# A change to a kernel

A Trainium2 kernel in raw Bass. Each change is traced through the code before it is run; then its result is given, and at the end why.

## The inputs

From the reference program:

~~~python
D_MODEL = 1024
BATCH = 1
SEQ = 1024
DEPTH = 1
DEC_BATCH = 1
DEC_SEQ = 32
PAST_LEN = 128
CHUNK = 64
D_POOL = 512
N_POOL_GROUPS = 4
POOL_GROUP = D_POOL // N_POOL_GROUPS
POOL_WINDOWS = (2, 4, 8, 16)
POOL_HIST = max(POOL_WINDOWS) - 1
D_CONV = 512
CONV_WIDTH = 31
CONV_HIST = CONV_WIDTH - 1
N_EXPERT_GROUPS = 4
EXPERTS_PER_GROUP = 8
TOP_K_INNER = 2
D_EXPERT = 256
IN_COLS = D_POOL + 2 * D_CONV + 2 * D_MODEL
RMS_EPS = 1e-6
LN_EPS = 1e-5
kernel_name = "gated_pool_conformer_hiermoe_stream"
_drawn_inputs = setup_inputs
def setup_inputs(seed: int = 0) -> dict:
    key = jax.random.key(seed)
    ks = jax.random.split(key, 24)
    n = lambda k, s, sc: jax.random.normal(k, s, jnp.float32) * sc
    G, E, F = N_EXPERT_GROUPS, EXPERTS_PER_GROUP, D_EXPERT
    return {
        'x_prompt': n(ks[0], (BATCH, SEQ, D_MODEL), 1.0),
        'x_sample': n(ks[1], (DEC_BATCH, DEC_SEQ, D_MODEL), 1.0),
        'state_pool': n(ks[2], (DEPTH, DEC_BATCH, POOL_HIST, D_POOL), 1.0),
        'state_conv': n(ks[3], (DEPTH, DEC_BATCH, CONV_HIST, D_CONV), 0.5),
        'g_mix': 1.0 + n(ks[4], (DEPTH, D_MODEL), 0.05),
        'w_in': n(ks[5], (DEPTH, D_MODEL, IN_COLS), D_MODEL ** -0.5),
        'w_pool_grp': n(ks[6], (DEPTH, N_POOL_GROUPS, POOL_GROUP, POOL_GROUP), POOL_GROUP ** -0.5),
        'pool_scale': 1.0 + n(ks[7], (DEPTH, D_POOL), 0.1),
        'w_pool_out': n(ks[8], (DEPTH, D_POOL, D_MODEL), D_POOL ** -0.5),
        'w_dw': n(ks[9], (DEPTH, CONV_WIDTH, D_CONV), CONV_WIDTH ** -0.5),
        'b_dw': n(ks[10], (DEPTH, D_CONV), 0.02),
        'ln_g': 1.0 + n(ks[11], (DEPTH, D_CONV), 0.05),
        'ln_b': n(ks[12], (DEPTH, D_CONV), 0.02),
        'w_conv_out': n(ks[13], (DEPTH, D_CONV, D_MODEL), D_CONV ** -0.5),
        'w_out': n(ks[14], (DEPTH, D_MODEL, D_MODEL), D_MODEL ** -0.5),
        'g_ffn': 1.0 + n(ks[15], (DEPTH, D_MODEL), 0.05),
        'w_rg': n(ks[16], (DEPTH, D_MODEL, G), D_MODEL ** -0.5),
        'b_rg': n(ks[17], (DEPTH, G), 0.01),
        'w_re': n(ks[18], (DEPTH, D_MODEL, G * E), D_MODEL ** -0.5),
        'b_re': n(ks[19], (DEPTH, G * E), 0.01),
        'w_gate': n(ks[20], (DEPTH, G, E, D_MODEL, F), D_MODEL ** -0.5),
        'w_up': n(ks[21], (DEPTH, G, E, D_MODEL, F), D_MODEL ** -0.5),
        'w_down': n(ks[22], (DEPTH, G, E, F, D_MODEL), F ** -0.5),
        'g_final': 1.0 + n(ks[23], (D_MODEL,), 0.05),
    }
def setup_inputs(seed=0):
    import zlib
    import numpy as np
    out = dict(_drawn_inputs(seed))
    spreads = {}
    factors = {'ln_b': 4.574, 'b_re': 3.455, 'b_rg': 5.94}
    for name, (base, spread) in spreads.items():
        noise = np.random.default_rng([zlib.crc32(name.encode()), seed]).standard_normal(out[name].shape)
        drawn = base * np.exp(spread * noise) if base else spread * noise
        out[name] = __import__('jax').numpy.asarray(drawn.astype(out[name].dtype))
    for name, factor in factors.items():
        out[name] = (out[name] * factor).astype(out[name].dtype)
    return out
~~~

## The kernel

This version passes the check below. Parts that the changes do not touch are left out, as marked.

~~~python
from contextlib import ExitStack
import concourse.bass as bass
from concourse import mybir
ACT = mybir.ActivationFunctionType
ALU = mybir.AluOpType
AX = mybir.AxisListType
F32 = mybir.dt.float32
F32R = mybir.dt.float32r
BF16 = mybir.dt.bfloat16
U32 = mybir.dt.uint32
I32 = mybir.dt.int32
P = 128
D = 1024
KD = D // P
# ... lines 15 to 17 left out
T = SEQ + DEC
TILES = (T + P - 1) // P
LAST = T - (TILES - 1) * P
# ... lines 21 to 25 left out
GR = D_POOL // P
# ... lines 27 to 32 left out
G = 4
E = 8
GE = G * E
F = 256
KF = F // P
NR = G + GE
CAP = 104
# ... lines 40 to 45 stand in the diff
WIDE = max(b - a for a, b in BATCHES)
RMS_EPS = 1e-6
LN_EPS = 1e-5
def build(nc, I, O):
    with ExitStack() as ctx:
        def sem(name):
            return ctx.enter_context(nc.semaphore(name))
        cursor = [16512]
        def region(nbytes):
            o = cursor[0]
            cursor[0] += (nbytes + 31) // 32 * 32
            assert cursor[0] <= 229344, cursor
            return o
        def at(name, shape, dt, offset):
            return nc.alloc_sbuf_tensor_at(name, shape, dt, offset=offset)
# ... lines 61 to 69 left out
        r_yp = region(2 * GR * T * 4)
        r_w = region(6 * KD * P * 4)
        r_s = region(2 * T * 4)
# ... lines 73 to 76 left out
        U = at("U", [P, GR, UW], F32, r_m)
        C = at("C", [P, GR, CWID], F32, r_uv)
        V = at("V", [P, GR, VW], F32, r_uv + GR * UW * 4)
        xs = at("xs", [P, XS, D], F32, r_yp)
        xn = at("xn", [P, XN, D], F32, r_yp + XS * D * 4)
        g_mix_b = at("g_mix_b", [P, D], F32, r_yp + (XS + XN) * D * 4)
        squares = at("squares", [P, D], F32, r_s)
        first_root = at("first_root", [P, 1], F32, r_s + 2 * D * 4)
        r_x = r_m + 30304
        W_AT = [(r_w + s * 4096, r_w + 12288 + s * 4096) for s in range(3)] + [(r_x, r_s + 4096)]
        w_raw = [at(f"w_raw{s}", [P, KD, P], F32, a) for s, (a, b) in enumerate(W_AT)]
        w_lo = [at(f"w_lo{s}", [P, KD, P], F32R, a) for s, (a, b) in enumerate(W_AT)]
        w_hi = [at(f"w_hi{s}", [P, KD, P], F32R, b) for s, (a, b) in enumerate(W_AT)]
# ... lines 90 to 106 left out
        S = at("S", [P, 2, T], F32, r_s)
# ... lines 108 to 118 left out
        ident = small("ident", [P, P])
# ... lines 120 to 135 left out
        def const(name, shape, dt=F32, start=None):
            if start is not None:
                cur[0] = start
            n = 2 if dt is BF16 else 4
# ... lines 140 to 157 left out
        assert cur[0] <= r_wo + 4096
        N9 = [P, TILES]
        m1 = const("m1", N9, start=r_s + 8192)
# ... lines 161 to 163 left out
        assert cur[0] <= r_s + 8448
        tg = const("tg", [P, WIDE, G], start=r_w + 23104)
# ... lines 166 to 172 left out
        assert cur[0] <= r_w + 24576
        Ek = const("Ek", [P, 2, TILES, GE], start=r_yp + 28320)
        A = const("A", [P, TILES, GE], BF16)
        tmp = const("tmp", [P, 2, WIDE, GE])
        assert cur[0] <= r_yp + 32768
        slot_f = const("slot_f", [P, CAP], start=r_yp + 32768)
        rank = const("rank", [P, 2, TILES])
        gmax = const("gmax", N9)
        dg = const("dg", [P, TILES, G])
        zsum = const("zsum", N9)
        ex = const("ex", N9)
        den = const("den", N9)
        ge8 = const("ge8", [P, PASSES - 1])
        assert cur[0] <= r_yp + 33792
        slot_rows = const("slot_rows", [P, 2, TILES, 2, GE], BF16, start=r_uv + 32768)
        assert cur[0] <= r_yp
        w_off = [r_yp, r_h, r_h + 24576, r_uv]
        wgu = [at(f"wgu{u}", [P, 2, KD, F], F32, w_off[u]) for u in range(WB)]
# ... lines 191 to 202 stand in the diff
        yy = at("yy", [P, TILES, 2, D], F32, r_uv)
        assert r_uv + TILES * 2 * D * 4 <= r_w + 24576
        wts = const("wts", [P, TILES, 2], start=r_h + 65536)
        g_idx = const("g_idx", [P, GE])
        wrap = const("wrap", [P, GE])
# ... lines 208 to 212 left out
        assert cur[0] <= r_m
        g_fin_b = at("g_fin_b", [P, D], F32, r_w + 16384)
        sq3 = at("sq3", [P, 2, D], F32, r_s)
# ... lines 216 to 218 left out
        ps = ctx.enter_context(nc.psum_tensor("ps", [P, 8, 512], F32))
# ... lines 220 to 281 left out
        s_h2st = [sem("s_h2st0"), sem("s_h2st1")]
        s_h2T = sem("s_h2T")
        s_h2c = sem("s_h2c")
        s_lg = sem("s_lg")
        s_rt = sem("s_rt")
        s_ra = sem("s_ra")
        s_re = sem("s_re")
        s_cum = sem("s_cum")
        s_rk = sem("s_rk")
        s_cnt = sem("s_cnt")
# ... lines 292 to 301 left out
        s_prep = sem("s_prep")
        s_tx = sem("s_tx")
        s_xtA = sem("s_xtA")
        s_xtD = sem("s_xtD")
        s_gu = sem("s_gu")
        s_sg = sem("s_sg")
        s_act = sem("s_act")
        s_prod = sem("s_prod")
        s_athi = sem("s_athi")
        s_dnhi = sem("s_dnhi")
        s_dnlo = sem("s_dnlo")
        s_down = sem("s_down")
# ... lines 314 to 322 left out
        s_yend = sem("s_yend")
        s_ps = sem("s_ps")
        s_fa = sem("s_fa")
        s_fo = sem("s_fo")
# ... lines 327 to 332 stand in the diff
        w_in_v = I["w_in"][0].rearrange("(k p) m -> p k m", p=P)
        xp = I["x_prompt"][0]
        block = ctx.enter_context(nc.Block())
        def x_rows(t):
            return (xp[t * P:(t + 1) * P, :], P) if t < TILES - 1 else (I["x_sample"][0], LAST)
        def wait(eng, s, v):
            if not isinstance(v, int) or v > 0:
                eng.wait_ge(s, v)
# ... lines 341 to 357 left out
        def last(i, u):
            return isinstance(i, int) and i == GE // WB - 1 and u == WB - 1
# ... lines 360 to 383 left out
        AT_PANEL = {p: m for m, p in enumerate(PANELS)}
# ... lines 385 to 393 left out
        EV_A = {p: i + 1 for i, p in enumerate(ev_A)}
        EV_D = {p: i + 1 for i, p in enumerate(ev_D)}
# ... lines 396 to 418 left out
        w_po_v = I["w_pool_out"][0].rearrange("(k p) m -> p k m", p=P)
        w_co_v = I["w_conv_out"][0].rearrange("(k p) m -> p k m", p=P)
        w_out_v = I["w_out"][0].rearrange("(k p) m -> p k m", p=P)
        TAIL = [TILES - 1] + list(range(TILES - 1))
        LN_PIECES = [(a, min(LN_W, CWID - a)) for a in range(0, CWID, LN_W)]
# ... lines 424 to 430 stand in the diff
        def _(sp):
            def panel_load(m):
                s, K = slot_of(m), depth(m)
                if m > FIRST:
# ... lines 435 to 438 left out
            def residual_load(n):
                h, t = divmod(n, TILES)
                src, rows = x_rows(t)
                sp.dma_start(xr[0:rows, n % 2, :], src[:, h * 512:(h + 1) * 512]).then_inc(s_xr[n % 2], 16)
            for t in range(TILES):
                src, n = x_rows(t)
                if t >= XS:
                    sp.wait_ge(s_xn, t - XS + 1)
                sp.dma_start(xs[0:n, t % XS, :], src).then_inc(s_x[t % XS], 16)
                if t == 0:
                    sp.dma_start(g_mix_b[:], I["g_mix"][0].partition_broadcast(P)).then_inc(s_const, 16)
                if t in (2, 3, 4):
                    panel_load(t - 2)
                if t == 5:
                    for q, v in enumerate(("b_dw", "ln_g", "ln_b", "pool_scale")):
                        sp.dma_start(vec_in[q * GR:(q + 1) * GR, :],
                                     I[v][0].rearrange("(g p) -> g p", p=P)).then_inc(s_hist, 16)
                    sp.dma_start(hist_in[:, 2, :], I["w_dw"][0]).then_inc(s_hist, 16)
                    sp.dma_start(hist_in[0:PH, 0, :], I["state_pool"][0, 0]).then_inc(s_hist, 16)
                    sp.dma_start(hist_in[0:HIST, 1, :], I["state_conv"][0, 0]).then_inc(s_hist, 16)
                if t == 6:
                    panel_load(3)
            sp.dma_start(grp_raw[:], I["w_pool_grp"][0].rearrange("g c d -> c g d")).then_inc(s_grpw, 16)
# ... lines 462 to 486 left out
            sp.dma_start(g_ffn_b[:], I["g_ffn"][0].partition_broadcast(P)).then_inc(s_rc, 16)
            sp.dma_start(g_col[:], I["g_ffn"][0].rearrange("(p c) -> p c", p=P)).then_inc(s_rc, 16)
            sp.dma_start(w_r[:, :, 0:G], I["w_rg"][0].rearrange("(p c) g -> p c g", p=P)).then_inc(s_rc, 16)
            sp.dma_start(w_r[:, :, G:NR], I["w_re"][0].rearrange("(p c) g -> p c g", p=P)).then_inc(s_rc, 16)
            sp.dma_start(b_r[:, 0:G], I["b_rg"][0].partition_broadcast(P)).then_inc(s_rc, 16)
            sp.dma_start(b_r[:, G:NR], I["b_re"][0].partition_broadcast(P)).then_inc(s_rc, 16)
            def h2_store(t):
# ... lines 494 to 498 left out
                sp.dma_start(H2[t * P:t * P + n, :], h2[0:n, t % 2, :]).then_inc(s_h2st[t % 2], 16)
            def store(i, t):
                n = P if t < TILES - 1 else LAST
                dst = O["y_prompt"][0, t * P:(t + 1) * P, :] if t < TILES - 1 else O["y_sample"][0]
                sp.wait_ge(s_fo, i + 1)
# ... lines 504 to 517 stand in the diff
                    sp.wait_ge(s_res, n - 1)
                    residual_load(n)
                if h == 1 and t >= 2:
                    h2_store(t - 2)
                    if t % 2 == 0:
# ... lines 523 to 536 left out
            sp.dma_start(g_fin_b[:], I["g_final"].partition_broadcast(P)).then_inc(s_gfin, 16)
# ... lines 538 to 552 left out
            for i, t in enumerate(TAIL):
# ... lines 554 to 557 left out
        def _(pool):
            pool.memset(ident[:], 0.0).then_inc(s_zero, 1)
            pool.wait_ge(s_zero, 1)
            pool.affine_select(out=ident[:], in_=ident[:], compare_op=ALU.not_equal, fill=1.0,
# ... lines 562 to 595 left out
            pool.wait_ge(s_h2st[0], 16 * (TILES // 2))
            for h in range(2):
                pool.wait_ge(s_res, (h + 1) * TILES)
                cols = slice(h * 512, (h + 1) * 512)
                pool.tensor_tensor(h2[0:LAST, 0, :].rearrange("r (c p) -> r p c", c=KD)[:, h * 64:(h + 1) * 64, :],
                                   x1[0:LAST, TILES - 1, cols].rearrange("r (p c) -> r p c", c=KD),
                                   g_ffn_b[0:LAST, cols].rearrange("r (p c) -> r p c", c=KD), ALU.mult).then_inc(s_xg8, 1)
            pool.wait_ge(s_o, 2 * TILES)
            pool.memset(X[:], 0.0).then_inc(s_ct, 1)
            pool.wait_ge(s_h2st[0], 16 * ((TILES + 1) // 2))
            pool.wait_ge(s_h2st[1], 16 * (TILES // 2))
# ... lines 607 to 638 left out
        def _(act):
# ... lines 640 to 645 left out
            def split_hi(m):
                s, K = slot_of(m), depth(m)
                act.wait_ge(s_w[s], 16 * load_count(m))
                act.activation(w_hi[s][:, 0:K], w_raw[s][:, 0:K], ACT.Copy).then_inc(s_whi, 1)
# ... lines 650 to 680 left out
            act.activation(grp_hi[:], grp_raw[:], ACT.Copy).then_inc(s_grphi, 1)
# ... lines 682 to 684 left out
            def diff_hi(n):
                g = GR - 1 - n
                act.wait_ge(s_diff, n + 1)
                act.activation(d_hi[:, g, :], diff[:], ACT.Copy).then_inc(s_dhi, 1)
# ... lines 689 to 693 left out
            def gate(m, c, dst):
                act.wait_ge(s_mm, mm_count(m, c))
                act.activation(dst[:, c * CH:(c + 1) * CH], ps[:, bank_of(m, c), 0:CH], ACT.Sigmoid).then_inc(s_evA, 1)
# ... lines 697 to 712 left out
            def ln_square(p):
                a, w = LN_PIECES[p]
                act.wait_ge(s_cen, p + 1)
                wait(act, s_var, p)
                act.activation(ln_sq[:, :, 0:w], C[:, :, a:a + w], ACT.Square).then_inc(s_csq, 1)
            def ln_root(p):
                w = LN_PIECES[p][1]
                act.wait_ge(s_var, p + 1)
                wait(act, s_norm, p)
# ... lines 722 to 731 left out
            def m_hi(j):
                act.wait_ge(s_madd, 3 * (j + 1))
                act.activation(h_hi[:, j, :], M[:, j, :], ACT.Copy).then_inc(s_mhi, 1)
            def wo_split_hi(h, q):
                act.wait_ge(s_wo[h][q], 16)
                act.activation(wo_hi[h][q][:], wo_raw[h][q][:], ACT.Copy).then_inc(s_wohi, 1)
# ... lines 738 to 783 left out
            for c in range(CHUNKS):
                act.wait_ge(s_madd, 3 * (KD - 1) + c + 1)
                act.activation(h_hi[:, KD - 1, c * CH:(c + 1) * CH], M[:, KD - 1, c * CH:(c + 1) * CH], ACT.Copy).then_inc(s_mhi, 1)
# ... lines 787 to 790 left out
            def h2_turned(t):
                n = P if t < TILES - 1 else LAST
                act.wait_ge(s_h2T, t + 1)
                wait(act, s_lg, t - 1)
                for q in range(2):
                    src = ps[:, 4 + q, :].rearrange("p (k t) -> p k t", k=4)[:, :, 0:n]
                    a = act.activation(h2T[:, t % 2, 4 * q:4 * q + 4, 0:n], src, ACT.Copy)
                a.then_inc(s_h2c, 1)
            def rows_low(q):
                lo, hi = BATCHES[q]
                for k in range(2):
                    act.wait_ge(s_ek, 2 * q + k + 1)
                    act.activation(slot_rows[:, k, lo:hi, 1], Ek[:, k, lo:hi], ACT.Copy, scale=row_lo[:]).then_inc(s_lo, 1)
            for t in range(TILES):
# ... lines 805 to 808 left out
                wait(act, s_sq2, t)
                act.activation(squares2[0:n, :], x1[0:n, t, :], ACT.Square, accum_out=sumsq[0:n, t:t + 1]).then_inc(s_sq2, 1)
                act.wait_ge(s_sq2, t + 1)
                act.activation(rstd[0:n, t:t + 1], sumsq[0:n, t:t + 1], ACT.Sqrt, scale=1.0 / D,
                               bias=eps_rms[0:n, :]).then_inc(s_std2, 1)
                if t < TILES - 1:
                    h2_turned(t)
# ... lines 816 to 836 stand in the diff
            def step(p, i, u):
                it = p * GE + i * WB + u
                b = u % 2
                if last(i, u):
# ... lines 841 to 857 stand in the diff
            act.activation(sumsq[:, 0:1], eps_rms[:], ACT.Sqrt).then_inc(s_yend, 1)
            for i, t in enumerate(TAIL):
                n = P if t < TILES - 1 else LAST
                if t in SUMMED:
# ... lines 862 to 864 left out
                wait(act, s_fq, i - 1)
# ... lines 866 to 870 left out
        def _(dve):
            def h_lo_split(t):
                n = P if t < TILES - 1 else LAST
                dve.wait_ge(s_hhi, t + 1)
                for q in range(2):
                    d = dve.tensor_tensor(h_lo[:, 4 * q:4 * q + 4, t * P:t * P + n], turned(t, q, n),
                                          h_hi[:, 4 * q:4 * q + 4, t * P:t * P + n].bitcast(F32), ALU.subtract)
                d.then_inc(s_hlo, 1)
            def split_lo(m):
                s, K = slot_of(m), depth(m)
                dve.wait_ge(s_whi, m + 1)
                dve.tensor_tensor(w_lo[s][:, 0:K], w_raw[s][:, 0:K], w_hi[s][:, 0:K].bitcast(F32),
                                  ALU.subtract).then_inc(s_wlo, 1)
            dve.wait_ge(s_const, 16)
            for t in range(TILES):
# ... lines 886 to 891 left out
                dve.scalar_tensor_tensor(out=xn[0:n, t % XN, :], in0=xs[0:n, t % XS, :], scalar=rstd[0:n, t:t + 1],
                                         in1=g_mix_b[0:n, :], op0=ALU.mult, op1=ALU.mult).then_inc(s_xn, 1)
# ... lines 894 to 901 left out
            dve.tensor_tensor(grp_lo[:], grp_raw[:], grp_hi[:].bitcast(F32), ALU.subtract).then_inc(s_grplo, 1)
# ... lines 903 to 951 left out
            def pool_group(m):
# ... lines 953 to 955 left out
                src = U[:, g, :]
                for k in range(g + 1):
                    lag, lo = 1 << k, (2 << k) - 1
                    link(dve.tensor_tensor(win[:, k % 2, lo:UW], src[:, lo:UW], src[:, lo - lag:UW - lag], ALU.add))
                    src = win[:, k % 2, :]
                dve.tensor_tensor(diff[:, 0:w - 1], src[:, PH:PH + w - 1], inv_cnt[:, 0:w - 1], ALU.mult).then_inc(s_pool, 1)
# ... lines 962 to 966 left out
                dve.scalar_tensor_tensor(out=diff[:, SEQ:T], in0=src[:, UW - DEC:UW], scalar=1.0 / w,
                                         in1=U[:, g, UW - DEC:UW], op0=ALU.mult, op1=ALU.subtract).then_inc(s_diff, 1)
            def diff_lo(n):
# ... lines 970 to 972 left out
                dve.tensor_tensor(d_lo[:, g, :], diff[:], d_hi[:, g, :].bitcast(F32), ALU.subtract).then_inc(s_dlo, 1)
            def group_lo(i):
                g, c = GRP[i]
                dve.wait_ge(s_yhi, i + 1)
                dve.scalar_tensor_tensor(out=y_lo[:, g, c * CH:(c + 1) * CH], in0=ps[:, 6 + i % 2, 0:CH],
                                         scalar=vecs[:, SCALE + g:SCALE + g + 1],
                                         in1=y_hi[:, g, c * CH:(c + 1) * CH].bitcast(F32),
                                         op0=ALU.mult, op1=ALU.subtract).then_inc(s_ylo, 1)
            def gated(m):
# ... lines 982 to 986 left out
                for c in range(CHUNKS):
                    dve.wait_ge(s_evA, EV_A[(AT_PANEL[("gp", j)], c)])
                    dve.wait_ge(s_mm, mm_count(m, c))
                    dve.tensor_tensor(M[:, j, c * CH:(c + 1) * CH], S[:, j % 2, c * CH:(c + 1) * CH],
                                      ps[:, bank_of(m, c), 0:CH], ALU.mult).then_inc(s_evD, 1)
            def merged(m):
                j = PANELS[m][1]
                for c in range(CHUNKS):
# ... lines 995 to 997 left out
                    dve.tensor_tensor(gc, gc, ps[:, bank_of(m, c), 0:CH], ALU.mult).then_inc(s_evD, 1)
# ... lines 999 to 1002 left out
            def m_lo(j):
                dve.wait_ge(s_mhi, j + 1)
                dve.tensor_tensor(h_lo[:, j, :], M[:, j, :], h_hi[:, j, :].bitcast(F32), ALU.subtract).then_inc(s_mlo, 1)
            def wo_split_lo(h, q):
                dve.wait_ge(s_wohi, 4 * h + q + 1)
                dve.tensor_tensor(wo_lo[h][q][:], wo_raw[h][q][:], wo_hi[h][q][:].bitcast(F32), ALU.subtract).then_inc(s_wolo, 1)
            def wide(ap, w):
                return ap.unsqueeze(1).to_broadcast((P, GR, w))
            def ln_centre(p):
                a, w = LN_PIECES[p]
                dve.wait_ge(s_mean, p + 1)
                dve.tensor_tensor(C[:, :, a:a + w], C[:, :, a:a + w], wide(ps[:, 6, 0:w], w), ALU.subtract).then_inc(s_cen, 1)
            def ln_scale(p):
# ... lines 1016 to 1019 left out
                dve.tensor_tensor(C[:, :, a:a + w], C[:, :, a:a + w], wide(ln_rstd[:, 0:w], w), ALU.mult).then_inc(s_norm, 1)
            def swish_split(p):
# ... lines 1022 to 1026 left out
                dve.tensor_tensor(a_lo[:, :, a:e], C[:, :, a:e], a_hi[:, :, a:e].bitcast(F32), ALU.subtract).then_inc(s_alo, 1)
# ... lines 1028 to 1106 left out
            for c in range(CHUNKS):
                dve.wait_ge(s_mhi, KD + c)
                dve.tensor_tensor(h_lo[:, KD - 1, c * CH:(c + 1) * CH], M[:, KD - 1, c * CH:(c + 1) * CH],
                                  h_hi[:, KD - 1, c * CH:(c + 1) * CH].bitcast(F32), ALU.subtract).then_inc(s_mlo, 1)
# ... lines 1111 to 1114 left out
            def h2_tile(t):
                dve.wait_ge(s_rs2, t + 1)
                wait(dve, s_h2st[t % 2], 16 * (t // 2))
                dve.scalar_tensor_tensor(out=h2[:, t % 2, :].rearrange("r (c p) -> r p c", c=KD),
                                         in0=x1[:, t, :].rearrange("r (p c) -> r p c", c=KD), scalar=rstd[:, t:t + 1],
                                         in1=g_ffn_b[:].rearrange("r (p c) -> r p c", c=KD),
                                         op0=ALU.mult, op1=ALU.mult).then_inc(s_h2, 1)
            done = [0]
            def chain(op):
                done[0] += 1
                op.then_inc(s_rt, 1)
                dve.wait_ge(s_rt, done[0])
            def logit_row(t):
                n = P if t < TILES - 1 else LAST
                dve.wait_ge(s_lg, t + 1)
                dve.wait_ge(s_rs2, t + 1)
                dve.scalar_tensor_tensor(out=L[0:n, t, :], in0=ps[0:n, 6, t * NR:(t + 1) * NR],
                                         scalar=rstd[0:n, t:t + 1], in1=b_r[0:n, :], op0=ALU.mult, op1=ALU.add).then_inc(s_lrow, 1)
# ... lines 1133 to 1135 left out
            def choose(q):
# ... lines 1137 to 1166 left out
                for k in range(2):
                    dve.wait_ge(s_ek, 2 * q + k + 1)
                    chain(dve.tensor_tensor(slot_rows[:, k, lo:hi, 0], Ek[:, k, lo:hi, :], b3(row_hi[:, lo:hi], GE), ALU.mult))
# ... lines 1170 to 1172 left out
            def place(q):
# ... lines 1174 to 1177 left out
                chain(dve.tensor_tensor(tmp[:, :, 0:nb, :], Ek[:, :, lo:hi, :], ranks.unsqueeze(1).to_broadcast((P, 2, nb, GE)), ALU.mult))
                chain(dve.tensor_reduce(rank[:, :, lo:hi], tmp[:, :, 0:nb, :], AX.X, ALU.add))
                for k in range(2):
                    placed(k, lo, hi).then_inc(s_where, 1)
            for n in range(2 * TILES):
                h, t = divmod(n, TILES)
                rows = P if t < TILES - 1 else LAST
                dve.wait_ge(s_o, n + 1)
                dve.wait_ge(s_xr[n % 2], 16 * (n // 2 + 1))
                dve.tensor_tensor(x1[0:rows, t, h * 512:(h + 1) * 512], xr[0:rows, n % 2, :], ps[0:rows, n % 4, :],
# ... lines 1188 to 1190 left out
                if n == 6:
                    dve.wait_ge(s_rc, 16 * 6)
                    dve.tensor_tensor(w_r[:], w_r[:], g_col[:].unsqueeze(2).to_broadcast((P, KD, NR)), ALU.mult).then_inc(s_wr, 1)
# ... lines 1194 to 1206 left out
            dve.wait_ge(s_lg, TILES - 2)
            for q in range(2):
                src = ps[:, 4 + q, :].rearrange("p (k t) -> p k t", k=4)[:, :, 0:LAST]
                d = dve.tensor_copy(h2T[:, (TILES - 1) % 2, 4 * q:4 * q + 4, 0:LAST], src)
# ... lines 1211 to 1215 left out
            def passes_and_weights():
                dve.tensor_tensor(dg[:], L[:, :, 0:G], b3(gmax[:], G), ALU.subtract).then_inc(s_ra, 1)
                dve.tensor_tensor(ex[:], m2[:], m1[:], ALU.subtract).then_inc(s_ra, 1)
                dve.wait_ge(s_cnt, 1)
                chain(dve.tensor_reduce(nmax[:], ps[:, 5, 0:GE], AX.X, ALU.max))
# ... lines 1221 to 1240 stand in the diff
                dve.tensor_copy(g_now[0:CAP, u:u + 1], column(g_idx, e)).then_inc(s_gc, 1)
            def y_out(it, u, uses, e):
                dve.wait_ge(s_down, it + 1)
                wait(dve, s_ys[u], 16 * uses)
                dve.tensor_copy(s_now[0:CAP, u:u + 1], column(s_idx, e))
                dve.tensor_copy(Y[u][0:CAP, 512:1024], ps[0:CAP, 5 + 2 * (u % 2), :]).then_inc(s_yD, 1)
            def down_lo(it, u, halves):
                dve.wait_ge(s_dnhi, it + 1)
                for c in range(KF):
                    op = dve.tensor_tensor(wdn_lo[u][:, c, :], wdn[u][:, c, :], halves[c][:].bitcast(F32), ALU.subtract)
                op.then_inc(s_dnlo, 1)
            def step(p, i, u):
                it = p * GE + i * WB + u
                b = u % 2
                if not (isinstance(i, int) and i == GE // WB - 1):
                    g_column(i * WB + u + WB, u)
# ... lines 1257 to 1279 stand in the diff
                    step_no[0] += 1
                    op.then_inc(s_prep, 1)
                    dve.wait_ge(s_prep, p * PREP + step_no[0])
                if not isinstance(p, int):
                    for k in range(2):
                        placed(k, 0, TILES).then_inc(s_where, 1)
                dve.wait_ge(s_rows, p + 1)
                slots = ps[0:CAP, FIND_BANK if isinstance(p, int) else FIND_AGAIN, 0:4 * GE]
                parts = slots.rearrange("p (h e) -> p e h", h=4)
                prep(dve.tensor_reduce(found[0:CAP, 0:WB], parts[:, 0:WB, :], AX.X, ALU.add))
                dve.tensor_scalar(g_now[0:CAP, 0:WB], found[0:CAP, 0:WB], -1.0, TOP, ALU.mult, ALU.add).then_inc(s_gc, WB)
                prep(dve.tensor_reduce(found[0:CAP, WB:GE], parts[:, WB:GE, :], AX.X, ALU.add))
                prep(dve.tensor_scalar(g_idx[0:CAP], found[0:CAP], -1.0, TOP, ALU.mult, ALU.add))
                prep(dve.tensor_scalar(s_idx[0:CAP], found[0:CAP], -2.0, 2.0 * TOP, ALU.mult, ALU.add))
                prep(dve.tensor_reduce(wrap[0:CAP], slots[:, 2 * GE:4 * GE].rearrange("p (h e) -> p e h", h=2), AX.X, ALU.add))
                prep(dve.scalar_tensor_tensor(out=s_idx[0:CAP], in0=wrap[0:CAP], scalar=0.0, in1=s_idx[0:CAP],
# ... lines 1296 to 1303 stand in the diff
            for q, t in enumerate(SUMMED):
                for k in range(2):
                    dve.tensor_scalar(w_diag[:, q, k, :], ident[:], wts[:, t, k:k + 1], None, ALU.mult).then_inc(s_wd, 1)
            def rows_of(t):
                return P if t < TILES - 1 else LAST
            def add_expert(t, k, s_done):
                n = rows_of(t)
                dve.scalar_tensor_tensor(out=x1[0:n, t, :], in0=yy[0:n, t, k, :], scalar=wts[0:n, t, k:k + 1],
                                         in1=x1[0:n, t, :], op0=ALU.mult, op1=ALU.add).then_inc(s_done, 1)
# ... lines 1313 to 1317 left out
            def finish(t):
# ... lines 1319 to 1322 left out
                dve.scalar_tensor_tensor(out=x1[0:n, t, :], in0=total(t, n), scalar=rstd[0:n, t:t + 1],
                                         in1=g_fin_b[0:n, :], op0=ALU.mult, op1=ALU.mult).then_inc(s_fo, 1)
# ... lines 1325 to 1339 left out
        def _(pe):
            def product(m, c, hi, lo):
                s, K = slot_of(m), depth(m)
                for k in range(K):
                    for q, (a, r) in enumerate(((w_hi, hi), (w_hi, lo), (w_lo, hi))):
# ... lines 1345 to 1347 left out
            def turn(t):
# ... lines 1349 to 1352 left out
                for k in range(KD):
                    op = pe.transpose(turned(t, k // 4, n)[:, k % 4, :], xn[0:n, t % XN, k * P:(k + 1) * P], ident[0:n, 0:n])
# ... lines 1355 to 1421 left out
            def mean(p):
# ... lines 1423 to 1426 left out
                wait(pe, s_cen, p)
                ln_sum(lambda g: C[:, g, a:a + w], 6, p, s_mean)
            def variance(p):
                w = LN_PIECES[p][1]
                pe.wait_ge(s_csq, p + 1)
                wait(pe, s_lstd, p)
# ... lines 1433 to 1462 left out
            def h2_turn(t):
                n = P if t < TILES - 1 else LAST
                pe.wait_ge(s_res, TILES + t + 1)
                wait(pe, s_h2c, t)
# ... lines 1467 to 1470 left out
            def logits(t):
# ... lines 1472 to 1478 left out
                wait(pe, s_lrow, t)
# ... lines 1480 to 1482 left out
                m.then_inc(s_lg, 1)
# ... lines 1484 to 1510 left out
            def out_part(n, ks):
                h, t = divmod(n, TILES)
                for k in ks:
# ... lines 1514 to 1521 left out
                    for q, (a, w) in enumerate(((hi, wo_hi), (lo, wo_hi), (hi, wo_lo))):
# ... lines 1523 to 1560 left out
            m.then_inc(s_cnt, 1)
            def x_turn(it, u, quarter):
                pe.wait_ge(s_xg[u], 16 * (quarter + 1))
                wait(pe, s_xtA, it)
                wait(pe, s_xtD, it)
                for c in range(KD):
# ... lines 1567 to 1572 stand in the diff
                wait(pe, s_yA, it - 1)
                wait(pe, s_yD, it - 1)
                pe.wait_ge(s_dnlo, it + 1)
                for h in range(2):
                    cols = slice(h * 512, (h + 1) * 512)
# ... lines 1578 to 1604 stand in the diff
                else:
                    wait(pe, s_yA, p * GE)
                    for k in range(2):
                        pe.wait_ge(s_where, 2 * p + 2 + k + 1)
                        for t in range(TILES):
# ... lines 1610 to 1617 left out
            def residual(t):
                for h in range(2):
                    pe.matmul(ps[:, t + h, :], ident[:], x1[:, t, h * 512:(h + 1) * 512], start=True, stop=False)
# ... lines 1621 to 1636 left out
_INS = ['x_prompt', 'x_sample', 'state_pool', 'state_conv', 'g_mix', 'w_in', 'w_pool_grp', 'pool_scale',
        'w_pool_out', 'w_dw', 'b_dw', 'ln_g', 'ln_b', 'w_conv_out', 'w_out', 'g_ffn', 'w_rg', 'b_rg', 'w_re',
        'b_re', 'w_gate', 'w_up', 'w_down', 'g_final']
# ... lines 1640 to 1657 left out
~~~

## The check

Each version is built for the chip and then run in the instruction-level simulator with its race detector on. The run must end, and the outputs must be finite and agree with the reference within bounds. A version can fail by a data race, a semaphore race, a deadlock, NaN or inf, wrong values, a read of memory that it has not written, or a refusal by the build. The simulator fills memory that was never written with NaN and refuses most reads of bytes that still belong to an earlier tile.

## Change 1, to the kernel above

~~~diff
--- before.py
+++ after.py
@@ -40,6 +40,8 @@
 PASSES = (T + CAP - 1) // CAP
 TOP = 2048.0
 WB = 4
+PAIRS = 3
+WHOLE = KD - 2 * PAIRS
 SUMMED = (0, 2, 4, 6)
 EARLY = 6
 BATCHES = ((0, EARLY), (EARLY, TILES))
@@ -191,12 +193,17 @@
         wdn = [at(f"wdn{u}", [P, KF, D], F32, w_off[u] + 16384) for u in range(WB)]
         X = at("X", [P, 4, D], F32, r_h + 49152)
         Y = [at(f"Y{u}", [P, D], F32, o) for u, o in enumerate((r_uv + 24576, r_uv + 28672, r_s + 4352, r_wo))]
-        XT = at("XT", [P, 2, KD, P], F32, r_yp + 24576)
+        XT = at("XT", [P, WHOLE, P], F32, r_yp + 24576)
+        XT_hi = at("XT_hi", [P, KD - WHOLE, P], F32R, r_yp + 24576 + WHOLE * P * 4)
+        XT_lo = at("XT_lo", [P, KD - WHOLE, P], F32R, r_yp + 24576 + KD * P * 4)
+        assert 24576 + (2 * KD - WHOLE) * P * 4 <= 32768
+        wgu_lo = [at(f"wgu_lo{u}", [P, 2, KD, F], F32R, w_off[u]) for u in range(WB)]
+        wgu_hi = [at(f"wgu_hi{j}", [P, 2, 2, F], F32R, (r_w + 4096, r_w + 8192, r_s)[j]) for j in range(PAIRS)]
         where = at("where", [P, 2, TILES, CAP], BF16, r_yp + 24576)
-        sg = at("sg", [P, 2, KF, P], F32, r_w)
-        AT_hi = at("AT_hi", [P, 2, KF, P], F32R, r_w + 2048)
-        AT_lo = at("AT_lo", [P, 2, KF, P], F32R, r_w + 4096)
-        AT = at("AT", [P, KF, P], F32, r_w + 6144)
+        sg = at("sg", [P, F], F32, r_w)
+        act_out = at("act_out", [P, F], F32, r_w + 1024)
+        AT_hi = at("AT_hi", [P, KF, P], F32R, r_w + 2048)
+        AT_lo = at("AT_lo", [P, KF, P], F32R, r_w + 3072)
         wdn_hi = [at("wdn_hi0", [P, D], F32R, r_w + 20480), at("wdn_hi1", [P, D], F32R, r_w + 12288)]
         end_hi = [at(f"end_hi{c}", [P, D], F32R, r_h + 49152 + c * 4096) for c in range(KF)]
         wdn_lo = [at(f"wdn_lo{u}", [P, KF, D], F32R, w_off[u] + 16384) for u in range(WB)]
@@ -327,6 +334,10 @@
         s_tri = sem("s_tri")
         s_ct = sem("s_ct")
         s_wl = [sem(f"s_wl{u}") for u in range(WB)]
+        s_wn = [sem(f"s_wn{u}") for u in range(WB)]
+        s_gh = sem("s_gh")
+        s_gl = sem("s_gl")
+        s_tact = sem("s_tact")
         s_xg = [sem(f"s_xg{u}") for u in range(4)]
         s_ys = [sem(f"s_ys{u}") for u in range(WB)]
         s_yy = [sem(f"s_yy{t}") for t in range(TILES)]
@@ -424,7 +435,14 @@
         ADDED = [t for t in TAIL if t not in SUMMED]
         def total(t, n):
             return ps[:, t:t + 2, :].rearrange("p h d -> p (h d)") if t in SUMMED else x1[0:n, t, :]
+        def act_turned(u):
+            return ps[:, 2 + u % 2, 0:KF * P].rearrange("p (c t) -> p c t", c=KF)[:, :, 0:CAP]
+        def pair(j):
+            return slice(WHOLE + 2 * j, WHOLE + 2 * j + 2)
+        def split_chunks(rows=P):
+            return ps[:, 0:2, :].rearrange("p b (c t) -> p (b c) t", c=4)[:, WHOLE:KD, 0:CAP]
         BIAS, LN_G, LN_B, SCALE = 0, GR, 2 * GR, 3 * GR
+        PREP = 10
         RANK_BANK = (7, 3)
         FIND_BANK, FIND_AGAIN = 2, 4
         @block.sync
@@ -504,14 +522,14 @@
                 sp.dma_start(dst, x1[0:n, t, :]).then_inc(s_out, 16)
             gate_v = I["w_gate"][0].rearrange("g e (p c) f -> (g e) p c f", p=P)
             up_v = I["w_up"][0].rearrange("g e (p c) f -> (g e) p c f", p=P)
-            down_v = I["w_down"][0].rearrange("g e (c p) d -> (g e) p c d", p=P)
+            down_v = I["w_down"][0].rearrange("g e (p c) d -> (g e) p c d", p=P)
             def load(e, it, u, part=None):
                 parts = ((gate_v, wgu[u][:, 0], s_gu), (up_v, wgu[u][:, 1], s_gu), (down_v, wdn[u][:], s_down))
                 for src, dst, s_used in parts if part is None else parts[part:part + 1]:
                     if part is None:
                         wait(sp, s_used, it - WB + 1)
                     s1 = src[e] if isinstance(e, int) else src[bass.ds(e, 1)].rearrange("a p k f -> (a p) k f")
-                    sp.dma_start(dst, s1).then_inc(s_wl[u], 16)
+                    sp.dma_start(dst, s1).then_inc(s_wn[u] if src is down_v else s_wl[u], 16)
             for n in range(2 * TILES):
                 h, t = divmod(n, TILES)
                 if n >= 2:
@@ -816,21 +834,34 @@
             act.wait_ge(s_xg8, 2)
             act.wait_ge(s_rs2, TILES)
             act.activation(h2[0:LAST, 0, :], h2[0:LAST, 0, :], ACT.Copy, scale=rstd[0:LAST, TILES - 1:TILES]).then_inc(s_h2e, 1)
+            def gate_hi(u, loads, j):
+                act.wait_ge(s_wl[u], 32 * loads)
+                act.activation(wgu_hi[j][:], wgu[u][:, :, pair(j), :], ACT.Copy).then_inc(s_gh, 1)
+            act.wait_ge(s_h2st[1], 16 * (TILES // 2))
+            act.wait_ge(s_lg, TILES)
+            for j in range(PAIRS):
+                gate_hi(0, 1, j)
             rows_low(1)
-            act.wait_ge(s_ra, 1)
-            act.activation(dg[:], dg[:], ACT.Exp).then_inc(s_re, 1)
-            act.wait_ge(s_ra, 2)
-            act.activation(ex[:], ex[:], ACT.Exp).then_inc(s_re, 1)
-            def x_turned(it, b):
+            def exponentials():
+                act.wait_ge(s_ra, 1)
+                act.activation(dg[:], dg[:], ACT.Exp).then_inc(s_re, 1)
+                act.wait_ge(s_ra, 2)
+                act.activation(ex[:], ex[:], ACT.Exp).then_inc(s_re, 1)
+            def x_turned(it):
                 act.wait_ge(s_tx, it + 1)
-                wait(act, s_gu, it - 1)
-                act.activation(XT[:, b, 0:4, 0:CAP], ps[:, 0, :].rearrange("p (c t) -> p c t", c=4)[:, :, 0:CAP], ACT.Copy).then_inc(s_xtA, 1)
+                wait(act, s_gu, it)
+                act.activation(XT[:, :, 0:CAP], ps[:, 0, :].rearrange("p (c t) -> p c t", c=4)[:, 0:WHOLE, 0:CAP], ACT.Copy)
+                act.activation(XT_hi[:, :, 0:CAP], split_chunks(), ACT.Copy).then_inc(s_xtA, 1)
+            def at_hi(u, it):
+                act.wait_ge(s_tact, it + 1)
+                wait(act, s_down, it)
+                act.activation(AT_hi[:, :, 0:CAP], act_turned(u), ACT.Copy).then_inc(s_athi, 1)
             def y_out(it, u, uses):
                 act.wait_ge(s_down, it + 1)
                 wait(act, s_ys[u], 16 * uses)
                 act.activation(Y[u][0:CAP, 0:512], ps[0:CAP, 4 + 2 * (u % 2), :], ACT.Copy).then_inc(s_yA, 1)
             def down_hi(p, i, u, halves):
-                act.wait_ge(s_wl[u], 48 * (p * (GE // WB) + i + 1))
+                act.wait_ge(s_wn[u], 16 * (p * (GE // WB) + i + 1))
                 for c in range(KF):
                     op = act.activation(halves[c][:], wdn[u][:, c, :], ACT.Copy)
                 op.then_inc(s_dnhi, 1)
@@ -841,17 +872,28 @@
                     act.wait_ge(s_tx, it + 1)
                     down_hi(p, i, u, end_hi)
                 act.wait_ge(s_gu, it + 1)
-                wait(act, s_act, it - 1)
-                act.activation(sg[:, b, :, 0:CAP], ps[:, 2 + b, 0:KF * CAP].rearrange("p (c t) -> p c t", c=KF), ACT.Silu).then_inc(s_sg, 1)
-                if not (isinstance(i, int) and i == GE // WB - 1 and u == WB - 1):
-                    x_turned(it + 1, 1 - b)
+                wait(act, s_prod, it)
+                act.activation(sg[0:CAP, :], ps[0:CAP, 2 + b, 0:F], ACT.Silu).then_inc(s_sg, 1)
+                nu, nloads = (u + 1) % WB, p * (GE // WB) + i + (u + 1) // WB + 1
+                if not last(i, u):
+                    gate_hi(nu, nloads, 0)
+                    x_turned(it + 1)
+                    gate_hi(nu, nloads, 1)
                 if not (isinstance(i, int) and i == 0 and u == 0):
                     y_out(it - 1, (u - 1) % WB, p * (GE // WB) + i + (u - 1) // WB)
+                at_hi(u, it)
                 if not last(i, u):
+                    for j in range(2, PAIRS):
+                        gate_hi(nu, nloads, j)
                     wait(act, s_down, it)
                     down_hi(p, i, u, wdn_hi)
             def one(p):
-                x_turned(p * GE, 0)
+                if not isinstance(p, int):
+                    for j in range(PAIRS):
+                        gate_hi(0, p * (GE // WB) + 1, j)
+                x_turned(p * GE)
+                if isinstance(p, int):
+                    exponentials()
                 groups(act, step, p)
                 y_out(p * GE + GE - 1, WB - 1, (p + 1) * (GE // WB) - 1)
             rounds(act, one)
@@ -1221,20 +1263,20 @@
                 chain(dve.tensor_tensor(ge8[:], nmax[:].to_broadcast((P, PASSES - 1)), thr[:], ALU.is_gt))
                 chain(dve.tensor_reduce(np_f[:], ge8[:], AX.X, ALU.add))
                 dve.tensor_scalar(np_i[:], np_f[:], 1.0, None, ALU.add).then_inc(s_np, 1)
-                dve.wait_ge(s_h2st[0], 16 * ((TILES + 1) // 2))
-                dve.wait_ge(s_h2st[1], 16 * (TILES // 2))
-                for half in (AT_hi, AT_lo):
-                    chain(dve.memset(half[:, :, :, CAP:P].bitcast(F32), 0.0))
                 dve.wait_ge(s_re, 2)
                 chain(dve.tensor_reduce(zsum[:], dg[:], AX.X, ALU.add))
                 chain(dve.tensor_scalar(den[:], ex[:], 1.0, None, ALU.add))
                 chain(dve.tensor_tensor(den[:], den[:], zsum[:], ALU.mult))
                 chain(dve.reciprocal(wts[:, :, 0], den[:]))
                 chain(dve.tensor_tensor(wts[:, :, 1], wts[:, :, 0], ex[:], ALU.mult))
-            def x_turned(it, b):
-                dve.wait_ge(s_tx, it + 1)
-                wait(dve, s_gu, it - 1)
-                dve.tensor_copy(XT[:, b, 4:8, 0:CAP], ps[:, 1, :].rearrange("p (c t) -> p c t", c=4)[:, :, 0:CAP]).then_inc(s_xtD, 1)
+            def gate_lo(it, u, j):
+                dve.wait_ge(s_gh, it * PAIRS + j + 1)
+                dve.tensor_tensor(wgu_lo[u][:, :, pair(j), :], wgu[u][:, :, pair(j), :], wgu_hi[j][:].bitcast(F32),
+                                  ALU.subtract).then_inc(s_gl, 1)
+            def x_turned(it):
+                dve.wait_ge(s_xtA, it + 1)
+                wait(dve, s_gu, it)
+                dve.tensor_tensor(XT_lo[:, :, 0:CAP], split_chunks(), XT_hi[:, :, 0:CAP].bitcast(F32), ALU.subtract).then_inc(s_xtD, 1)
             def column(ap, e):
                 return ap[0:CAP, e:e + 1] if isinstance(e, int) else ap[0:CAP, bass.ds(e, 1)]
             def g_column(e, u):
@@ -1257,23 +1299,22 @@
                 if last(i, u):
                     down_lo(it, u, end_hi)
                 dve.wait_ge(s_sg, it + 1)
-                wait(dve, s_down, it - 1)
-                wait(dve, s_act, it)
-                dve.tensor_tensor(AT[:, :, 0:CAP], sg[:, b, :, 0:CAP],
-                                  ps[:, 2 + b, KF * CAP:2 * KF * CAP].rearrange("p (c t) -> p c t", c=KF),
-                                  ALU.mult).then_inc(s_prod, 1)
-                dve.wait_ge(s_prod, it + 1)
-                dve.tensor_copy(AT_hi[:, b, :, 0:CAP], AT[:, :, 0:CAP]).then_inc(s_athi, 1)
-                dve.wait_ge(s_athi, it + 1)
-                dve.tensor_tensor(AT_lo[:, b, :, 0:CAP], AT[:, :, 0:CAP], AT_hi[:, b, :, 0:CAP].bitcast(F32),
-                                  ALU.subtract).then_inc(s_act, 1)
-                if not (isinstance(i, int) and i == GE // WB - 1 and u == WB - 1):
-                    x_turned(it + 1, 1 - b)
+                wait(dve, s_tact, it)
+                dve.tensor_tensor(act_out[0:CAP, :], sg[0:CAP, :], ps[0:CAP, 2 + b, F:2 * F], ALU.mult).then_inc(s_prod, 1)
+                nu = (u + 1) % WB
+                if not last(i, u):
+                    gate_lo(it + 1, nu, 0)
+                    x_turned(it + 1)
+                    gate_lo(it + 1, nu, 1)
                 if not (isinstance(i, int) and i == 0 and u == 0):
                     y_out(it - 1, (u - 1) % WB, p * (GE // WB) + i + (u - 1) // WB, i * WB + u - 1)
+                dve.wait_ge(s_athi, it + 1)
+                dve.tensor_tensor(AT_lo[:, :, 0:CAP], act_turned(u), AT_hi[:, :, 0:CAP].bitcast(F32),
+                                  ALU.subtract).then_inc(s_act, 1)
                 if not last(i, u):
+                    for j in range(2, PAIRS):
+                        gate_lo(it + 1, nu, j)
                     down_lo(it, u, wdn_hi)
-            PREP = 7
             def one(p):
                 step_no = [0]
                 def prep(op):
@@ -1296,8 +1337,18 @@
                                               op0=ALU.is_gt, op1=ALU.add))
                 prep(dve.tensor_scalar(rank[:], rank[:], -float(CAP), None, ALU.add))
                 if isinstance(p, int):
+                    dve.wait_ge(s_cnt, 1)
+                for half in (XT[:], XT_hi[:].bitcast(F32), XT_lo[:].bitcast(F32)):
+                    prep(dve.memset(half[:, :, CAP:P], 0.0))
+                if isinstance(p, int):
+                    dve.wait_ge(s_h2st[0], 16 * ((TILES + 1) // 2))
+                    for half in (AT_hi, AT_lo):
+                        chain(dve.memset(half[:, :, CAP:P].bitcast(F32), 0.0))
+                for j in range(PAIRS):
+                    gate_lo(p * GE, 0, j)
+                x_turned(p * GE)
+                if isinstance(p, int):
                     passes_and_weights()
-                x_turned(p * GE, 0)
                 groups(dve, step, p)
                 y_out(p * GE + GE - 1, WB - 1, (p + 1) * (GE // WB) - 1, GE - 1)
             rounds(dve, one)
@@ -1567,6 +1618,12 @@
                     r = P if c == 0 else CAP
                     m = pe.transpose(ps[:, c // 4, (c % 4) * P:(c % 4) * P + r], X[0:r, u, c * P:(c + 1) * P], ident[0:r, 0:r])
                 m.then_inc(s_tx, 1)
+            def act_turn(it, u):
+                pe.wait_ge(s_prod, it + 1)
+                turned_in = act_out[0:CAP, :].rearrange("r (p c) -> r c p", c=KF)
+                for c in range(KF):
+                    m = pe.transpose(ps[:, 2 + u % 2, c * P:c * P + CAP], turned_in[:, c, :], ident[0:CAP, 0:CAP])
+                m.then_inc(s_tact, 1)
             def down(it, u, halves):
                 b = u % 2
                 pe.wait_ge(s_act, it + 1)
@@ -1578,27 +1635,34 @@
                     for c in range(KF):
                         for q, (a, w) in enumerate(((AT_hi, halves[c][:, cols]), (AT_lo, halves[c][:, cols]),
                                                     (AT_hi, wdn_lo[u][:, c, cols]))):
-                            m = pe.matmul(ps[:, 4 + 2 * b + h, :], a[:, b, c, :], w, start=(c + q == 0),
+                            m = pe.matmul(ps[:, 4 + 2 * b + h, :], a[:, c, :], w, start=(c + q == 0),
                                           stop=(c == KF - 1 and q == 2))
                 m.then_inc(s_down, 1)
             def step(p, i, u):
                 it = p * GE + i * WB + u
                 b = u % 2
+                both = ps[:, 2 + b, :].rearrange("p (h f) -> p h f", h=2)
+                if isinstance(i, int) and i == 0 and u == 0:
+                    pe.wait_ge(s_prep, (p + 1) * PREP)
                 pe.wait_ge(s_xtA, it + 1)
+                wait(pe, s_act, it - 1)
+                pe.wait_ge(s_wl[u], 32 * (p * (GE // WB) + i + 1))
+                for c in range(WHOLE):
+                    pe.matmul(both, XT[:, c, :], wgu[u][:, :, c, :], start=(c == 0), stop=False)
                 pe.wait_ge(s_xtD, it + 1)
-                wait(pe, s_act, it - 1)
-                pe.wait_ge(s_wl[u], 48 * (p * (GE // WB) + i + 1))
-                for h in range(2):
-                    for f in range(KF):
-                        o = (h * KF + f) * CAP
-                        for c in range(KD):
-                            m = pe.matmul(ps[:, 2 + b, o:o + CAP], wgu[u][:, h, c, f * P:(f + 1) * P], XT[:, b, c, 0:CAP],
-                                          start=(c == 0), stop=(c == KD - 1))
+                for j in range(PAIRS):
+                    pe.wait_ge(s_gl, it * PAIRS + j + 1)
+                    for k in range(2):
+                        c = WHOLE + 2 * j + k
+                        for q, (a, w) in enumerate(((XT_hi, wgu_hi[j][:, :, k, :]), (XT_lo, wgu_hi[j][:, :, k, :]),
+                                                    (XT_hi, wgu_lo[u][:, :, c, :]))):
+                            m = pe.matmul(both, a[:, c - WHOLE, :], w, start=False, stop=(c == KD - 1 and q == 2))
                 m.then_inc(s_gu, 1)
-                if not (isinstance(i, int) and i == GE // WB - 1 and u == WB - 1):
+                if not last(i, u):
                     x_turn(it + 1, (u + 1) % WB, p * (GE // WB) + i + (u + 1) // WB)
                 if not (isinstance(i, int) and i == 0 and u == 0):
                     down(it - 1, (u - 1) % WB, wdn_hi)
+                act_turn(it, u)
             def one(p):
                 if isinstance(p, int):
                     keep_running(0, 14)
~~~

### Trace

1. Hunks in order.
   - Constants: `PAIRS = 3`, `WHOLE = 2`.
   - Buffers: XT becomes `[P,2,128]`; XT_hi, XT_lo, wgu_lo (aliasing wgu), wgu_hi and act_out are new; sg, AT_hi, AT_lo lose their double buffer.
   - Semaphores: s_wn, s_gh, s_gl, s_tact.
   - Helpers over banks 0-1 and 2+u%2; PREP 7 to 10.
   - SP: down_v becomes `(p c)`; down loads count on s_wn.
   - ACT: gate_hi, x_turned, at_hi, exponentials moved after x_turned.
   - DVE: gate_lo, x_turned, step order, pad memsets, passes_and_weights moved.
   - PE: act_turn, and gate/up matmuls with tokens as output rows.

2. Layout. wgu_hi is 2\*2\*256\*4 = 4096 bytes: r_w+4096..8192, 8192..12288 and r_s..4096. wdn_hi1 starts at r_w+12288, and wdn_hi0 at 20480. Y[2] starts at r_s+4352, m1 at r_s+8192. sg is r_w..1024, act_out ..2048, AT_hi ..3072, AT_lo ..4096. No live overlap among these. XT is r_yp+24576..25600, XT_hi ..28672, XT_lo ..31744, under the asserted 32768 and below rank/dg.

3. XT_hi and XT_lo overlie `where` (24576..28320), Ek (28320..30624) and A (..31200). Can they be overwritten early? ACT rows_low(1) reads Ek to make slot_rows, which the find matmuls take before s_rows. DVE passes `dve.wait_ge(s_rows, p + 1)` before the memsets, and `dve.wait_ge(s_cnt, 1)` for the count on A. ACT writes 0:CAP only after s_tx, which follows g_now, the gather and the transpose. PE matmuls complete in program order, as the Trainium skill's tensor page states, so the earlier reads are done.

4. Pads. The stationary operands now use all 128 columns. CAP:P of XT, XT_hi, XT_lo is memset in every pass, which XT and XT_hi need because `where` is rewritten over them in later passes. PE waits `s_prep >= (p + 1) * PREP` before step 0. The same wait covers the DVE reading bank 2 as FIND_BANK, a job that s_xtD did before. ACT writes 0:CAP, disjoint from the pads. AT_hi/AT_lo pads are memset once after s_h2st[0] reaches 80; nothing later named here lies on r_w+2048..4096 until `yy` is loaded after the last pass.

5. Removed DVE wait on s_h2st[1]: who guards r_w+4096 onward now? ACT's `act.wait_ge(s_h2st[1], 16 * (TILES // 2))` and `s_lg >= TILES` stand before the first gate_hi. The offsets of h2, h2T and squares2 are in left-out lines, so that exact cover cannot be added up; both waits fit an h2 slot and the h2T reads. sg at r_w is written only after gu(0), which needs s_xtD, which DVE raises after its s_h2st[0] wait.

6. Load counts. Gate and up give 32 per load on s_wl, down gives 16 on s_wn. gate_hi(0,1,·) waits 32; in step (i,u) nloads = p\*8+i+(u+1)//4+1: u=3, i=0 gives slot 0, 64. PE waits 32\*(p\*8+i+1). down_hi waits 16\*(...). A reload is gated by s_gu or s_down, whose matmuls sit behind the full count, so no two loads mix in one wait.

7. s_gh/s_gl order. Pass 0 starts with 3 for it=0; step it adds j=0, 1, 2 for it+1, so counts are 3(it+1)+j+1. Step 31 adds none, and the next pass begins with three at p\*GE. gate_lo uses the same numbers. wgu_hi[j] is overwritten after ACT's `s_gu >= it+1`, past all its PE reads. gate_lo writes over wgu in place, elementwise, after ACT's read; PE's plain F32 chunks are 0 and 1 while the pairs cover 2..7.

8. Could the new order deadlock? At step it=1: PE does gu(1), x_turn(2), down(0), act_turn(1). ACT: sg(1), gate_hi 0, x_turned(2), gate_hi 1, y_out(0) on s_down 1, at_hi on s_tact 2, gate_hi 2, down_hi. DVE: prod(1), gate_lo 0, x_turned, gate_lo 1, y_out(0), AT_lo, gate_lo 2, down_lo. down(0) needs s_act 1 and s_dnlo 1, both from step 0. act_turn(1) needs s_prod 2, produced before DVE's first block. No cycle. At p=0: DVE raises s_gc before x_turned, so gather, s_tx and s_xtA follow; ACT's exponentials come after x_turned, and DVE's s_ra after its own. ACT does not need s_ra earlier. Last step 31: ACT waits s_tx 32, then end_hi; s_dnhi stays in order.

9. PSUM banks. gu(it) writes bank 2+b whole (512 fp32). ACT reads the first half, DVE the second after s_sg. act_turn rewrites columns 0..103 and 128..231 after s_prod, so both readers are done. ACT reads it, then DVE after s_athi. gu(it+2) waits s_act it+1. Banks 0-1: ACT reads, DVE waits s_xtA, x_turn waits both. No two engines share a bank unordered. passes_and_weights reads bank 5 later than before: down(0) writes 4 and 5 only after s_act 1, which DVE raises after that read.

10. Single buffers. sg: `wait(act, s_prod, it)`. act_out: `wait(dve, s_tact, it)`. XT, XT_hi, XT_lo: s_gu it. AT_hi: s_down it; AT_lo: DVE's y_out has waited s_down it. At a pass start both engines' final y_out waited the last down. ACT's XT write has no increment of its own, but XT_hi behind it has; the skill's PSUM page calls the ScalarE queue strict FIFO.

11. Does passes_and_weights read anything overwritten by the earlier steps? m1, m2 begin at r_s+8192, above wgu_hi[2]. tg's block r_w+23104 lies under wdn_hi0, which ACT first writes after at_hi(0), i.e. after s_prod 1, hence after DVE's passes. dg and ex lie past r_yp+32768.

12. Values. Gate columns keep natural F order; act_turn takes `r (p c) -> r c p`, so chunk c, partition p is feature 2p+c, matching down_v `(p c)`. The x chunks keep their layout. `both` gets start on c=0 only; hi·hi, lo·hi, hi·lo follow, stop at the last. One zero region, one group. Output rows CAP..127 are zero and unread.

13. Legality. The moving operand is `[P,2,256]` = 512 columns into one 2 KiB bank. split_chunks merges because 4\*128 = 512. The DVE subtracts have at most one PSUM input. The F32R operands are written under F32R names by ACT or DVE; the pads use a bitcast memset. Seven more semaphores; the total is not printed.

14. Forecast. No fault found. The riskiest access is the first gate_hi into r_w+4096..12288 and r_s, closed by ACT's s_h2st[1] and s_lg waits as far as the printed lines go; next is the early XT padding, closed by s_rows, s_cnt and s_prep. The version should pass.

Verdict before the run: it passes the check (chance of passing: 80 in 100).

### Result

The version passed the check. It also gave the right result on a Trainium2 chip.

## Why change 1 passed

A near version failed with a data race:

~~~text
RaceCondition: Single-core race (core 0)
READ(XT_188) without proper synchronization with prior op WRITE(XT_188) which is DVE instruction #496, but this READ is only synchronized with DVE instructions through #489.
Prior Instruction I-3498 : DVE Memset wait:S[s_cnt]>=1 out=[dt.float32@XT_188_set+104:[[256, 128], [128, 2], [1, 24]]] mode=Const constant=0  update:S[s_prep]++1
Current Instruction I-8470 :  PE Matmult wait:S[s_wl0]>=32 out=[dt.float32@ps_set+1024:[[4096, 128], [1, 512]]] in=[dt.float32@wgu0_175_set:[[4096, 128], [2048, 2], [1, 256]], dt.float32@XT_188_set:[[256, 128], [1, 128]]] start_tensor_calc=True stop_tensor_calc=False tile_size=(128, 128) tile_position=(0, 0) 
~~~

From that version to this one:

~~~diff
--- before.py
+++ after.py
@@ -443,4 +443,5 @@
             return ps[:, 0:2, :].rearrange("p b (c t) -> p (b c) t", c=4)[:, WHOLE:KD, 0:CAP]
         BIAS, LN_G, LN_B, SCALE = 0, GR, 2 * GR, 3 * GR
+        PREP = 10
         RANK_BANK = (7, 3)
         FIND_BANK, FIND_AGAIN = 2, 4
@@ -1315,5 +1316,4 @@
                         gate_lo(it + 1, nu, j)
                     down_lo(it, u, wdn_hi)
-            PREP = 10
             def one(p):
                 step_no = [0]
@@ -1643,4 +1643,6 @@
                 b = u % 2
                 both = ps[:, 2 + b, :].rearrange("p (h f) -> p h f", h=2)
+                if isinstance(i, int) and i == 0 and u == 0:
+                    pe.wait_ge(s_prep, (p + 1) * PREP)
                 pe.wait_ge(s_xtA, it + 1)
                 wait(pe, s_act, it - 1)
~~~

The easiest place to break is the pad of `XT`. The transposed chunks are now the stationary operand `XT[:, c, :]`, all 128 columns, while ACT fills only `0:CAP`. Columns 104 to 127 come from a DVE memset through `prep`. The kernel before the change read `XT[:, b, c, 0:CAP]`, so it had no pad to order.

`s_xtA` alone does not cover that memset. ACT's copy follows `s_tx`, and the gather behind it, whose lines are left out, appears to need from DVE only `s_gc`, which DVE raises on `g_now` before the pads. `s_xtD` would cover it, but PE now waits for it after the `WHOLE` matmuls.

The line that keeps it right is `pe.wait_ge(s_prep, (p + 1) * PREP)` at `i == 0 and u == 0`. Seven earlier `prep` calls and three memsets make 10, the value of `PREP`, moved to where PE sees it.

The near version lacks that wait. Its message names the pair: the memset at `XT_188_set+104`, 24 columns in 2 chunks, which updates `s_prep`, and the PE matmul reading 128 columns. PE was ordered only through DVE #489, likely the `g_now` write: six `prep` calls and the memset bring the count to #496.

The rule, that a cross-engine read needs a wait covering the write, comes from the message and from the Trainium skill's architecture page on independent engines.

The trace in hindsight. The forecast was right. Step 4 decided it: it counted ten `prep` increments and tied PE's wait to the pads. Step 14 ranked the first `gate_hi` above the padding, yet named `s_prep` as what closes the padding; the near run shows how that padding breaks. Step 5 rested partly on left-out offsets of `h2`, `h2T` and `squares2`, and step 13 left the semaphore total open; the passing run and the chip result settle both for this version. Step 10 took strict FIFO as covering the completion of the unsignalled `XT` copy, which the quoted words do not state outright.

To carry over. When an operand widens from its filled columns to the full tile, find who writes the added columns and check that the consumer's first wait covers that write, not only the fill. Recheck this where an older wait that covered it moves behind the first read.
